# A change to a kernel

A Trainium2 kernel in raw Bass. Each change is traced through the code before it is run; then its result is given, and at the end why.

## The inputs

From the reference program:

~~~python
D_MODEL = 1024
BATCH = 1
SEQ = 1024
DEPTH = 1
DEC_BATCH = 8
DEC_SEQ = 4
PAST_LEN = 2048
PAGE_SIZE = 128
N_HEADS = 8
QK_NOPE = 64
QK_ROPE = 32
V_HEAD = 64
Q_RANK = 384
KV_RANK = 256
CONV_CH = 512
CONV_WIDTH = 31
D_ATT = N_HEADS * V_HEAD
D_MIX = D_ATT + CONV_CH
D_IN = Q_RANK + KV_RANK + QK_ROPE + 2 * CONV_CH
D_FF = 2816
PLE_DIM = 256
ROPE_BASE = 10000.0
EPS = 1e-6
Q_BLOCK = 128
SCALE = (QK_NOPE + QK_ROPE) ** -0.5
NEG_INF = -1e30
kernel_name = 'hymba_mla_conformer_macaron_ple_step'
~~~

The reference program's inputs, by name, type and shape:

~~~text
x_prompt: float32 [1, 1024, 1024]
x_sample: float32 [8, 4, 1024]
cache_ckv: float32 [1, 160, 128, 256]
cache_kpe: float32 [1, 160, 128, 32]
state_conv: float32 [1, 8, 30, 512]
page_table: int32 [8, 16]
p_prompt: float32 [1, 1, 1024, 256]
p_sample: float32 [1, 8, 4, 256]
g_ff1: float32 [1, 1024]
w1_gate: float32 [1, 1024, 2816]
w1_up: float32 [1, 1024, 2816]
w1_down: float32 [1, 2816, 1024]
g_mix: float32 [1, 1024]
w_in: float32 [1, 1024, 1696]
g_q: float32 [1, 384]
w_q_up: float32 [1, 384, 8, 96]
g_kv: float32 [1, 256]
w_uk: float32 [1, 256, 8, 64]
w_uv: float32 [1, 256, 8, 64]
conv_w: float32 [1, 31, 512]
conv_b: float32 [1, 512]
g_cn: float32 [1, 512]
b_cn: float32 [1, 512]
w_o: float32 [1, 1024, 1024]
g_ff2: float32 [1, 1024]
w2_gate: float32 [1, 1024, 2816]
w2_up: float32 [1, 1024, 2816]
w2_down: float32 [1, 2816, 1024]
g_ple: float32 [1, 1024]
w_pg: float32 [1, 1024, 1024]
b_pg: float32 [1, 1024]
w_pp: float32 [1, 256, 1024]
g_final: float32 [1024]
~~~

## The kernel

This version passes the check below. Parts that the changes do not touch are left out, as marked.

~~~python
from contextlib import ExitStack
import concourse.bass as bass
from concourse import mybir
P = 128
D_MODEL, SEQ, DEC_B, DEC_T = 1024, 1024, 8, 4
ROWS = SEQ + DEC_B * DEC_T
NRB = 3
RB = ROWS // NRB
KC = D_MODEL // P
D_FF = 2816
GROUPS = D_FF // (2 * P)
Q_RANK, KV_RANK, ROPE, NOPE, VH = 384, 256, 32, 64, 64
QC, VC = Q_RANK // P, KV_RANK // P
HEADS = 8
PAIRS = HEADS // 2
CONV_CH, TAPS = 512, 31
CC = CONV_CH // P
HIST = TAPS - 1
PAGE, N_PAGES = 128, 16
PAST = PAGE * N_PAGES
TH = HEADS * DEC_T
NEW = DEC_B * DEC_T
QB = SEQ // P
SCALE = (NOPE + ROPE) ** -0.5
EPS = 1e-6
RAW = 2
RING = 6
FFN_SLOTS = GROUPS * 6
WIN_TILES = 14
N_FF1 = 0
N_WIN = N_FF1 + FFN_SLOTS
N_WO = N_WIN + WIN_TILES
N_FF2 = N_WO + KC
N_PLE = N_FF2 + FFN_SLOTS
PLE_ORDER = ["pp0", "g0", "p0", "p1", "p2", "g1", "g2", "g3", "pp1", "g4", "g5", "g6", "g7"]
PLE_RING = {"pp0": 4, "g0": 5, "g1": 0, "g2": 1, "g3": 2, "pp1": 3, "g4": 5, "g5": 0, "g6": 1, "g7": 2}
N_ALL = N_PLE + len(PLE_ORDER)
FF2_RING = N_FF2 % RING
G_FF1, G_MIX, G_FF2, G_PLE, G_FIN = (KC * i for i in range(5))
G_Q = 5 * KC
G_KV = G_Q + QC
G_CN = G_KV + VC
B_CN = G_CN + CC
B_CONV = B_CN + CC
B_PG = B_CONV + CC
W_CONV = B_PG + KC
N_GAINS = W_CONV + CC * TAPS
PW_PE = 0
PW_NOPE = PW_PE + QC * 2 * ROPE
PW_UK = PW_NOPE + QC * P
PW_UV = PW_UK + VC * P
PW_UKT = PW_UV + VC * P
PW = PW_UKT + 2 * KV_RANK
DOWN = NRB * KC
T_FF1 = 0
T_WIN = T_FF1 + 6 * GROUPS
T_FF2 = T_WIN + CC * NRB
T_PLE = T_FF2 + 6 * GROUPS
Y_NORM1 = 0
Y_FF1 = Y_NORM1 + NRB
Y_WIN = Y_FF1 + DOWN * GROUPS + 2
WIN_SINGLES = ([(0, 0), (1, 0), (2, 0), "sum", (3, 0)] + [(j, r) for r in (1, 2) for j in range(4)]
               + [(j, r) for j in (4, 5) for r in range(NRB)])
Y_LAT = Y_WIN + len(WIN_SINGLES)
Y_LN = Y_LAT + 2 * NRB
Y_WO = Y_LN + 2 * NRB
WO_ORDER = ([(o, r) for o in (0, 1) for r in range(NRB)] + [(o, 0) for o in range(2, 8)]
# ... lines 68 to 70 left out
Y_PLE = Y_FF2 + DOWN * GROUPS + NRB
PLE_TILES = [(4 * half + i, r) for half in range(2) for r in range(NRB) for i in range(4)]
C96 = 3
K96 = (KV_RANK + ROPE) // C96
TOK = 256
TILES = PAST // TOK
LAST = 2 * TILES - 1
PPT = TOK // PAGE
LAT = KV_RANK + ROPE
BUFS = 4
LOOP_TAPS = QB
Z_PROJ = 12
class Tally:
    def __init__(self, eng, sem):
        self.eng, self.sem, self.n, self.off = eng, sem, 0, 0
    def hit(self, ins):
        ins.then_inc(self.sem, 1)
        self.n += 1
    def sync(self):
        self.eng.wait_ge(self.sem, self.off + self.n)
def program(nc, wstream, pairw, xT, hist, gains, trig, ident_d, tri_d, smask_d, cache,
            wuv_d, ptab_d, yT, ckvT, kpeT, convp, convs):
    f32, f32r, i32 = mybir.dt.float32, mybir.dt.float32r, mybir.dt.int32
    ALU, ACT, AX = mybir.AluOpType, mybir.ActivationFunctionType, mybir.AxisListType
    ctx = ExitStack()
    def scope():
        return ExitStack()
    def sb(st, name, shape, dt=f32):
        return st.enter_context(nc.sbuf_tensor(name, shape, dt))
    ident = sb(ctx, "ident", [P, P])
    ones = sb(ctx, "ones", [P, P])
    gain = sb(ctx, "gain", [P, N_GAINS])
# ... lines 103 to 120 left out
    SS = sb(zs, "SS", [P, 2, TOK + NEW])
# ... lines 122 to 129 left out
    sqs = sb(zb, "sqs", [P, QC, RB])
    vext = sb(zb, "vext", [P, CC, HIST + SEQ])
    vs = sb(zb, "vs", [P, CC, DEC_B, HIST + DEC_T])
# ... lines 133 to 157 left out
    V = sb(zc, "V", [P, QB, P])
# ... lines 159 to 174 left out
    PT = sb(zo, "PT", [P, 2, 2, SEQ])
    sb(zo, "pad_o2", [P, CC * ROWS - 4 * SEQ + CC * ROWS])
    cacc = sb(zo, "cacc", [P, CC, ROWS])
    zo.close()
    zb.close()
    ps = ctx.enter_context(nc.psum_tensor("ps", [P, 8, 512], f32))
    psf = ps[:, :, :].rearrange("p b n -> p (b n)")
    def sem(name):
        return ctx.enter_context(nc.semaphore(name))
    x_in = [sem(f"x_in{r}") for r in range(NRB)]
    const_in = sem("const_in")
    hist_in = sem("hist_in")
    raw_in = [sem(f"raw_in{i}") for i in range(RAW)]
    ready0 = sem("ready0")
# ... lines 189 to 197 left out
    n32_ready, n_high, n_ready = sem("n32_ready"), sem("n_high"), sem("n_ready")
# ... lines 199 to 210 left out
        sem(n) for n in ("ln_red", "ln_cent", "ln_sq", "ln_root", "ln_scaled", "ln_act", "ln_hi", "ln_lo"))
    c_in = [sem(f"c_in{i}") for i in range(BUFS)]
    c_used = sem("c_used")
    wuv_in = sem("wuv_in")
    lt_ready, lt_done = sem("lt_ready"), sem("lt_done")
    ss_ready, ss_max, ss_exp = sem("ss_ready"), sem("ss_max"), sem("ss_exp")
    pt_ready, pt_done = sem("pt_ready"), sem("pt_done")
    acc_done, olat_ready = sem("acc_done"), sem("olat_ready")
    ot_ready, ot_done = sem("ot_ready"), sem("ot_done")
    out_state = sem("out_state")
    dve_step, act_step = sem("dve_step"), sem("act_step")
    def rows(r):
        return slice(r * RB, (r + 1) * RB)
    def kap(i):
        return i if i < 4 else 4 + 2 * (i - 4)
    def load_tile(eng, n, seqs):
        if n >= BUFS:
            eng.wait_ge(c_used, n - BUFS + 1)
        grp, c = divmod(n, TILES)
        for j in seqs:
            for pg in range(PPT):
                at = (4 * grp + j) * N_PAGES + PPT * c + pg
                page = eng.value_load(ptab[0:1, at:at + 1], min_val=0, max_val=cache.shape[0] - 1)
                eng.dma_start(ctile[n % BUFS][:, j, pg, :], cache[page]).then_inc(c_in[n % BUFS], 16)
    block = ctx.enter_context(nc.Block())
    @block.sync
    def _(sp):
        for r in range(NRB):
            sp.dma_start(h[:, :, rows(r)], xT[:, :, rows(r)]).then_inc(x_in[r], 16)
            if r == 0:
                for s in range(RAW):
                    sp.dma_start(raw[s][:, :], wstream[s]).then_inc(raw_in[s], 16)
                sp.dma_start(gain[:, :], gains).then_inc(const_in, 16)
        sp.dma_start(ident[:, :], ident_d).then_inc(const_in, 16)
        sp.dma_start(tri[:, :], tri_d).then_inc(const_in, 16)
        sp.dma_start(smask[:, :, :], smask_d).then_inc(const_in, 16)
        sp.dma_start(ptab[:, :], ptab_d).then_inc(const_in, 16)
        with sp.Fori(0, (N_WO - RAW) // RAW) as g:
            for s in range(RAW):
# ... lines 250 to 254 left out
        with sp.Fori(1, PAIRS) as p:
            sp.wait_ge(proj_ready, Z_PROJ * p)
            sp.dma_start(pw[:, :], pairw[p]).then_inc(pw_in, 16)
        sp.wait_ge(const_in, 5 * 16)
        sp.wait_ge(proj_ready, Z_PROJ * PAIRS)
        load_tile(sp, 0, (0, 1, 2, 3))
        sp.wait_ge(rope_done, PAIRS)
        load_tile(sp, 1, (0, 1, 2, 3))
        sp.dma_start(wuv[:, :, :], wuv_d).then_inc(wuv_in, 16)
        sp.wait_ge(av_ready, PAIRS * QB)
        for n in range(2, LAST + 1):
            load_tile(sp, n, (0, 1, 2))
        sp.wait_ge(c_used, LAST + 1)
        for s in range(RAW):
            sp.dma_start(raw[(N_WO + s) % RAW][:, :], wstream[N_WO + s]).then_inc(raw_in[(N_WO + s) % RAW], 16)
# ... lines 270 to 278 left out
    def _(pool):
        nc.gpsimd.memset(ones[:, :], 1.0).then_inc(ready0, 1)
        nc.gpsimd.memset(stat[:, 23:24], EPS).then_inc(ready0, 1)
        nc.gpsimd.memset(stat[:, 16:17], 0.0).then_inc(pair_free, 2)
        nc.gpsimd.memset(stat[:, 17:18], 0.0).then_inc(one_free, 4)
        nc.gpsimd.memset(stat[:, 18:19], 0.0).then_inc(proj_free, 4)
        nc.gpsimd.memset(stat[:, 19:20], 0.0).then_inc(s_free, 2)
        nc.gpsimd.memset(stat[:, 20:21], 0.0).then_inc(t4_done, 1)
        nc.gpsimd.memset(stat[:, 21:22], 0.0).then_inc(t5_done, 1)
        nc.gpsimd.memset(stat[:, 22:23], 0.0).then_inc(av_lo, 2)
        pool.wait_ge(n_ready, 2 * NRB)
        nc.gpsimd.memset(vext[:, :, 0:HIST], 0.0).then_inc(ready0, 1)
        for c in range(CC):
            pool.dma_start(vs[:, c, :, 0:HIST], hist[:, c]).then_inc(hist_in, 16)
        pool.wait_ge(lat_norm, 2 * NRB)
        pool.dma_start(ckvT, ckv[:, :, :]).then_inc(out_state, 16)
        pool.wait_ge(kpe_ready, 1)
        pool.dma_start(kpeT, kpe[:, :]).then_inc(out_state, 16)
        pool.wait_ge(hist_in, 16 * CC)
        pool.wait_ge(pair_free, 2 + T_FF2)
        pool.dma_start(convp, vext[:, :, SEQ:SEQ + HIST]).then_inc(out_state, 16)
        for c in range(CC):
            pool.dma_start(convs[:, c], vs[:, c, :, DEC_T:DEC_T + HIST]).then_inc(out_state, 16)
        for r in range(NRB):
            pool.wait_ge(n32_ready, 4 * NRB + r + 1)
            pool.dma_start(yT[:, :, rows(r)], n32[:, :, :]).then_inc(y_out, 16)
        pool.wait_ge(y_out, 16 * NRB)
        pool.wait_ge(out_state, 16 * (3 + CC))
    @block.tensor
    def _(pe):
        def split_product(out, w_h, w_l, x_h, x_l, first, last):
            nc.tensor.matmul(out, w_l, x_h, start=first, stop=False)
            nc.tensor.matmul(out, w_h, x_l, start=False, stop=False)
            return nc.tensor.matmul(out, w_h, x_h, start=False, stop=last)
        def contract(out, ring, r, chunks=KC, src=(n_hi, n_lo), cols=0):
            for c in range(chunks):
                w = slice(cols + c * P, cols + (c + 1) * P)
                last = split_product(out, whi[ring][:, w], wlo[ring][:, w], src[0][:, c, rows(r)],
                                     src[1][:, c, rows(r)], c == 0, c == chunks - 1)
            return last
        def row_sum(y, wait_sem, wait_val, src):
            pe.wait_ge(wait_sem, wait_val)
            pe.wait_ge(one_free, y + 1)
            nc.tensor.matmul(ps[:, 4 + y % 4, 0:RB], ones[:, :], src, start=True, stop=True).then_inc(one_ready, 1)
        def norm_sum(norm, r, y):
            row_sum(y, sq_summed, NRB * norm + r + 1, red[:, :])
        def ffn(n0, t0, y0, norm, ring0):
            t0h = t0 - (CC * NRB if t0 else 0)
            def body(g, first, last):
                def hidden(t):
                    r, f = divmod(t, 2)
                    pe.wait_ge(w_split, 6 * g + (n0 + 2 * f + 1))
                    pe.wait_ge(n_ready, NRB * norm + r + 1)
                    pe.wait_ge(pair_free, 6 * g + (t0 + t + 1))
                    b = 2 * ((t0 + t) % 2)
                    contract(ps[:, b, 0:RB], (ring0 + 2 * f) % RING, r)
                    pe.wait_ge(w_split, 6 * g + (n0 + 2 * f + 2))
                    contract(ps[:, b + 1, 0:RB], (ring0 + 2 * f + 1) % RING, r).then_inc(pair_ready, 1)
                def down_part(o, r, f, y):
                    s = (ring0 + 4 + f) % RING
                    w = slice(o * P, (o + 1) * P)
                    return split_product(ps[:, 4 + y % 4, 0:RB], whi[s][:, w], wlo[s][:, w],
                                         hid_hi[:, f, rows(r)], hid_lo[:, f, rows(r)], f == 0, f == 1)
# ... lines 342 to 378 left out
            body(GROUPS - 1, False, True)
        pe.wait_ge(ready0, 2)
        norm_sum(0, 0, Y_NORM1)
        norm_sum(0, 1, Y_NORM1 + 1)
# ... lines 383 to 394 left out
        for c in range(CC):
            for r in range(NRB):
# ... lines 397 to 403 left out
                if 0 <= x < 2 * NRB:
                    row_sum(y, lat_red, x + 1, sqs[:, 0, :])
                    y += 1
        pe.wait_ge(const_in, 5 * 16)
        with pe.Fori(0, PAIRS) as p:
            pe.wait_ge(pw_in, 16 * p + 16)
            def proj(z, m, n, kc, col, width, rhs, col0=0):
                out = ps[0:m, 4 + z % 4, col0:col0 + n]
                for c in range(kc):
                    last = nc.tensor.matmul(out, pw[:, col + c * width:col + (c + 1) * width], rhs(c),
                                            start=(c == 0), stop=(c == kc - 1))
                return last
            for z in range(3):
                if z == 2:
                    pe.wait_ge(av_lo, QB * p + 2)
                pe.wait_ge(proj_free, Z_PROJ * p + (z + 1))
                proj(z, 2 * ROPE, RB, QC, PW_PE, 2 * ROPE, lambda c: cq[:, c, rows(z)]).then_inc(proj_ready, 1)
# ... lines 421 to 447 left out
            def scores(i):
                for hh in range(2):
                    pe.wait_ge(s_free, 2 * QB * p + (2 * i + hh + 1))
                    w = (i + 1) * P
                    for c in range(0, w, 512):
                        e = min(w, c + 512)
                        last = nc.tensor.matmul(psf[:, hh * 1024 + c:hh * 1024 + e], q[:, hh, i * P:(i + 1) * P],
                                                k[:, hh, c:e], start=True, stop=True)
                    last.then_inc(s_ready, 1)
            def transposes(i):
                for hh in range(2):
                    pe.wait_ge(p_norm, 2 * QB * p + (2 * i + hh + 1))
                    for c in range(0, i + 1, 4):
                        if i < 4:
# ... lines 462 to 464 left out
                        ready, done = ((t4_ready, t4_done), (t5_ready, t5_done))[bank - 4]
                        pe.wait_ge(done, 12 * p + (idx + 1))
                        for j in range(c, min(i + 1, c + 4)):
                            last = nc.tensor.transpose(ps[:, bank, (j - c) * P:(j - c + 1) * P],
                                                       pr[:, i % 2, hh, j * P:(j + 1) * P], ident[:, :])
                        last.then_inc(ready, 1)
            def values(i):
                pe.wait_ge(t4_done, 12 * p + (1 + kap(i + 1)))
                pe.wait_ge(t5_done, 12 * p + (1 + kap(i + 1)))
                pe.wait_ge(av_lo, QB * p + (i + 1))
                for j in range(i + 1):
                    for hh in range(2):
                        last = nc.tensor.matmul(ps[VH * hh:VH * (hh + 1), 6 + i % 2, 0:P],
                                                V[:, j, VH * hh:VH * (hh + 1)], PT[:, i % 2, hh, j * P:(j + 1) * P],
                                                start=(j == 0), stop=(j == i))
                last.then_inc(av_ready, 1)
# ... lines 481 to 488 left out
        def latents_T(n, j):
            x = 4 * n + j
            if x >= 2:
                pe.wait_ge(lt_done, x - 1)
            for pg in range(PPT):
                for c in range(C96):
                    last = nc.tensor.transpose(ps[0:K96, 2 * (x % 2) + pg, c * P:(c + 1) * P],
                                               ctile[n % BUFS][:, j, pg, c * K96:(c + 1) * K96], ident[:, :])
            last.then_inc(lt_ready, 1)
# ... lines 498 to 516 left out
        def sample_probs_T(n):
            pe.wait_ge(ss_exp, n + 1)
            if n:
                pe.wait_ge(pt_done, n)
            for pg in range(PPT):
                last = nc.tensor.transpose(ps[:, 6, pg * P:(pg + 1) * P], SS[:, n % 2, pg * P:(pg + 1) * P],
                                           ident[:, :])
            if n % TILES == TILES - 1:
                last = nc.tensor.transpose(ps[0:NEW, 6, TOK:TOK + P], SS[:, n % 2, TOK:TOK + NEW], ident[:, :])
            last.then_inc(pt_ready, 1)
# ... lines 527 to 544 left out
        def outputs_T(grp):
            pe.wait_ge(olat_ready, grp + 1)
            pe.wait_ge(ot_done, grp + 1)
            for c in range(VC):
                last = nc.tensor.transpose(ps[:, 7, KV_RANK + c * P:KV_RANK + (c + 1) * P], olat[:, c * P:(c + 1) * P],
                                           ident[:, :])
            last.then_inc(ot_ready, 1)
# ... lines 552 to 618 left out
    def _(act):
        step = Tally(act, act_step)
        def high(n, ring, idx=None, add=0):
            act.wait_ge(raw_in[n % RAW], 16 * (n // RAW + 1) + 8 * add)
            nc.scalar.activation(whi[ring][:, :], raw[n % RAW][:, :], ACT.Copy).then_inc(w_hi, 1)
        def squares(norm, r, sem_, val, src=h, dst=sq, ready=sq_ready, summed=sq_summed):
            act.wait_ge(sem_, val)
            kk = NRB * norm + r
            if kk:
                act.wait_ge(summed, kk)
            nc.scalar.activation(dst[:, :, :], src[:, :, rows(r)], ACT.Square).then_inc(ready, 1)
        def norm_high(norm, r):
            act.wait_ge(n32_ready, NRB * norm + r + 1)
            nc.scalar.activation(n_hi[:, :, rows(r)], n32[:, :, :], ACT.Copy).then_inc(n_high, 1)
        def norm_root(norm, r, y, then_high=True):
            act.wait_ge(one_ready, y + 1)
            if norm == 4 and r:
                act.wait_ge(n32_ready, NRB * norm + r)
            nc.scalar.activation(rstd[:, :], ps[:, 4 + y % 4, 0:RB], ACT.Sqrt, scale=1.0 / D_MODEL,
                                 bias=stat[:, 23:24]).then_inc(root, 1)
            if norm < 4 and then_high:
                norm_high(norm, r)
        def ffn(n0, t0, y0, norm, ring0, nexts):
            def body(g, first, last):
                def hidden(t):
                    r, f = divmod(t, 2)
                    act.wait_ge(pair_ready, 6 * g + (t0 + t + 1))
                    act.wait_ge(pair_free, 6 * g + (t0 + t + 1))
                    nc.scalar.activation(gact[:, t % 2, :], ps[:, 2 * ((t0 + t) % 2), 0:RB], ACT.Silu)\
                        .then_inc(act_gate, 1)
                    act.wait_ge(pair_free, 6 * g + (t0 + t + 3))
                    nc.scalar.activation(hid_hi[:, f, rows(r)], prod[:, t % 2, :], ACT.Copy).then_inc(hid_high, 1)
                def next_high(i):
                    if not last:
                        high(n0 + 6 + i, (ring0 + i) % RING, add=6 * g)
                    elif i < len(nexts):
                        high(*nexts[i])
# ... lines 656 to 685 left out
            body(GROUPS - 1, False, True)
        act.wait_ge(ready0, 2)
        high(N_FF1, 0)
        high(N_FF1 + 1, 1)
# ... lines 690 to 700 left out
        def lat_squares(m, r):
            n_src, c = ((cq, QC), (ckv, VC))[m]
            act.wait_ge(one_free, 4 + Y_WIN + WIN_SINGLES.index((4, 2)) + 1)
            if NRB * m + r:
                act.wait_ge(lat_norm, NRB * m + r)
            nc.scalar.activation(sqs[:, 0:c, :], n_src[:, :, rows(r)], ACT.Square).then_inc(lat_sq, 1)
        def gate(c, r):
            t = T_WIN + c * NRB + r
            act.wait_ge(pair_ready, t + 1)
            b = 2 * (t % 2) + 1
            if r < NRB - 1:
                nc.scalar.activation(vext[:, c, HIST + r * RB:HIST + (r + 1) * RB], ps[:, b, 0:RB], ACT.Sigmoid)\
                    .then_inc(act_gate, 1)
            else:
                nc.scalar.activation(vext[:, c, HIST + r * RB:HIST + SEQ], ps[:, b, 0:SEQ - r * RB], ACT.Sigmoid)
                nc.scalar.activation(vs[:, c, :, HIST:HIST + DEC_T],
                                     ps[:, b, SEQ - r * RB:RB].rearrange("p (b t) -> p b t", b=DEC_B), ACT.Sigmoid)\
                    .then_inc(act_gate, 1)
        def lat_root_(x):
            m, r = divmod(x, NRB)
            y = Y_LAT + x
            act.wait_ge(one_ready, y + 1)
            nc.scalar.activation(sqs[:, 1, :], ps[:, 4 + y % 4, 0:RB], ACT.Sqrt, scale=1.0 / (P * (QC, VC)[m]),
                                 bias=stat[:, 23:24]).then_inc(lat_root, 1)
# ... lines 725 to 738 left out
        with act.Fori(0, PAIRS) as p:
            def evac(z, dsts):
                act.wait_ge(proj_ready, Z_PROJ * p + (z + 1))
                for d, s in dsts:
                    last = nc.scalar.activation(d, s, ACT.Copy)
                last.then_inc(proj_free, 1)
# ... lines 745 to 759 left out
            def untile(i):
                for x in range(1 if i < 4 else 2):
                    act.wait_ge(t4_ready, 12 * p + (kap(i) + x + 1))
                    n = min(i + 1, 4) * P
                    nc.scalar.activation(PT[:, i % 2, x, 0:n], ps[:, 4, 0:n], ACT.Copy).then_inc(t4_done, 1)
            def high_av(i):
                act.wait_ge(av_ready, QB * p + (i + 1))
                nc.scalar.activation(n_hi[:, p, i * P:(i + 1) * P], ps[:, 6 + i % 2, 0:P], ACT.Copy).then_inc(av_hi, 1)
            for i in range(QB):
                if i:
                    untile(i - 1)
                for hh in range(2):
                    u = 2 * i + hh
                    act.wait_ge(s_max, 2 * QB * p + (u + 1))
                    w = (i + 1) * P
                    nc.scalar.activation(pr[:, i % 2, hh, 0:w], psf[:, 1024 * hh:1024 * hh + w], ACT.Exp,
# ... lines 776 to 780 left out
            high_av(QB - 1)
        act.wait_ge(const_in, 5 * 16)
        def latents_out(n, j):
            if n >= 2:
                act.wait_ge(ss_ready, n - 1)
            x = 4 * n + j
            act.wait_ge(lt_ready, x + 1)
            b = 2 * (x % 2)
            nc.scalar.activation(ttile[n % 2][:, j, :, :].rearrange("p c (g t) -> p g c t", g=PPT),
                                 ps[0:K96, b:b + 2, 0:C96 * P].rearrange("p g (c t) -> p g c t", c=C96), ACT.Copy)\
                .then_inc(lt_done, 1)
        def probs_out(n):
            act.wait_ge(pt_ready, n + 1)
            if n >= 2:
                act.wait_ge(c_used, n - 1)
            if n % TILES == TILES - 1:
                nc.scalar.activation(PT2[0:NEW, n % 2, PPT, :], ps[0:NEW, 6, TOK:TOK + P], ACT.Copy)
            nc.scalar.activation(PT2[:, n % 2, 0:PPT, :], ps[:, 6, 0:TOK].rearrange("p (g t) -> p g t", g=PPT), ACT.Copy)\
                .then_inc(pt_done, 1)
        def sample_exp(n):
            act.wait_ge(ss_max, n + 1)
            if n >= 2:
                act.wait_ge(pt_ready, n - 1)
                act.wait_ge(acc_done, n - 1)
            m, e, neg = n % 2, (n - 1) % 2, stat[:, 2 + n % 2:3 + n % 2]
            if n % TILES:
                nc.scalar.activation(stat[:, 4 + m:5 + m], stat[:, e:e + 1], ACT.Exp, bias=neg, scale=SCALE)
            w = TOK + (NEW if n % TILES == TILES - 1 else 0)
            nc.scalar.activation(SS[:, m, 0:w], ps[:, 4 + m, 0:w], ACT.Exp, bias=neg, scale=SCALE,
                                 accum_out=stat[:, 6 + m:7 + m]).then_inc(ss_exp, 1)
        act.wait_ge(av_ready, PAIRS * QB)
        load_tile(act, 2, (3,))
        load_tile(act, 3, (3,))
        for n in range(LAST + 3):
            for j in range(4):
                if n <= LAST:
                    latents_out(n, j)
                if j == 1 and n >= 2:
                    probs_out(n - 2)
            if 1 <= n <= LAST + 1:
                sample_exp(n - 1)
            if BUFS <= n + 2 <= LAST:
                load_tile(act, n + 2, (3,))
        act.wait_ge(av_ready, PAIRS * QB + 1)
        nc.scalar.activation(n_hi[:, 0:PAIRS, SEQ:ROWS], ps[:, 6, 0:PAIRS * NEW].rearrange("p (a n) -> p a n", a=PAIRS),
                             ACT.Copy).then_inc(av_hi, 1)
        for r in range(NRB):
            act.wait_ge(ln_cent, r + 1)
            nc.scalar.activation(lnsq[:, :, :], cacc[:, :, rows(r)], ACT.Square).then_inc(ln_sq, 1)
            y = Y_LN + 2 * r + 1
            act.wait_ge(one_ready, y + 1)
            nc.scalar.activation(sqs[:, 2, :], ps[:, 4 + y % 4, 0:RB], ACT.Sqrt, scale=1.0 / CONV_CH,
# ... lines 833 to 838 left out
            act.wait_ge(ln_act, CC * (r + 1))
            nc.scalar.activation(n_hi[:, CC:KC, rows(r)], cacc[:, :, rows(r)], ACT.Copy).then_inc(ln_hi, 1)
        for o in range(KC):
            if o >= RING:
                act.wait_ge(one_ready, Y_WO + NRB * (o - RING + 1))
            high(N_WO + o, (N_WO + o) % RING)
        def wo_y(tile):
            return Y_WO + WO_ORDER.index(tile)
# ... lines 847 to 865 left out
        for i, (o, r) in enumerate(PLE_TILES):
# ... lines 867 to 869 left out
            nc.scalar.activation(gact[:, t % 2, :], ps[:, 2 * (t % 2), 0:RB], ACT.Sigmoid,
                                 bias=gain[:, B_PG + o:B_PG + o + 1]).then_inc(act_gate, 1)
            if i == 2:
                norm_root(3, 2, Y_PLE - 1)
# ... lines 874 to 883 left out
    def _(ve):
        step = Tally(ve, dve_step)
        def low(n, ring, add=0):
            ve.wait_ge(w_hi, n + 1 + add)
            nc.vector.tensor_tensor(wlo[ring][:, :], raw[n % RAW][:, :], whi[ring][:, :].bitcast(f32), ALU.subtract)\
                .then_inc(w_split, 1)
        def norm_sum(norm, r, y):
            ve.wait_ge(sq_ready, NRB * norm + r + 1)
            if y is not None:
                ve.wait_ge(one_ready, y + 1)
            nc.vector.tensor_reduce(red[:, :], sq[:, :, :].rearrange("p c n -> p n c"), AX.X, ALU.add)\
                .then_inc(sq_summed, 1)
        def norm_recip(norm, r):
            ve.wait_ge(root, NRB * norm + r + 1)
            nc.vector.reciprocal(rstd[:, :], rstd[:, :]).then_inc(one_free, 1)
# ... lines 899 to 913 left out
        def add_tile(o, r, y, factor, base=0):
            ve.wait_ge(one_ready, base + (y + 1))
            nc.vector.scalar_tensor_tensor(out=h[:, o, rows(r)], in0=ps[:, 4 + y % 4, 0:RB], scalar=factor,
                                           in1=h[:, o, rows(r)], op0=ALU.mult, op1=ALU.add).then_inc(one_free, 1)
        def ffn(n0, t0, y0, norm, ring0, nexts, g_this, g_next):
            t0h = t0 - (CC * NRB if t0 else 0)
            def body(g, first, last):
                def hidden(t):
                    r, f = divmod(t, 2)
                    ve.wait_ge(act_gate, 6 * g + (t0 + t + 1))
                    nc.vector.tensor_tensor(prod[:, t % 2, :], gact[:, t % 2, :],
                                            ps[:, 2 * ((t0 + t) % 2) + 1, 0:RB], ALU.mult).then_inc(pair_free, 1)
                    ve.wait_ge(hid_high, 6 * g + (t0h + t + 1))
                    nc.vector.tensor_tensor(hid_lo[:, f, rows(r)], prod[:, t % 2, :],
                                            hid_hi[:, f, rows(r)].bitcast(f32), ALU.subtract).then_inc(hid_ready, 1)
                def next_low(i):
                    if not last:
                        low(n0 + 6 + i, (ring0 + i) % RING, 6 * g)
                    elif i < len(nexts):
                        low(*nexts[i])
                def adds(r, lo, hi):
                    for o in range(lo, hi):
                        add_tile(o, r, y0 + KC * r + (r if last else 0) + o, 0.5, DOWN * g)
# ... lines 937 to 973 left out
        norm_sum(0, 0, None)
        ve.wait_ge(const_in, 5 * 16)
        norm_sum(0, 1, Y_NORM1)
        norm_apply(0, 0, Y_NORM1, G_FF1)
# ... lines 978 to 984 left out
        def take(j, r):
            yy = Y_WIN + WIN_SINGLES.index((j, r))
            ve.wait_ge(one_ready, yy + 1)
            dst = (cq[:, j, rows(r)] if j < QC else ckv[:, j - QC, rows(r)] if j < QC + VC else kpe[:, rows(r)])
            src = ps[:, 4 + yy % 4, 0:RB] if j < QC + VC else ps[0:ROPE, 4 + yy % 4, 0:RB]
            nc.vector.tensor_copy(dst, src).then_inc(one_free, 1)
        def lat_sum(m, r):
            ve.wait_ge(lat_sq, NRB * m + r + 1)
            for x in range(1, (QC, VC)[m]):
                last = nc.vector.tensor_tensor(sqs[:, 0, :], sqs[:, 0, :], sqs[:, x, :], ALU.add)
                if x < (QC, VC)[m] - 1:
                    step.hit(last)
                    step.sync()
            last.then_inc(lat_red, 1)
        def lat_apply(m, r):
            src, c, g0 = ((cq, QC, G_Q), (ckv, VC, G_KV))[m]
            yy = Y_LAT + NRB * m + r
            ve.wait_ge(lat_root, NRB * m + r + 1)
            nc.vector.reciprocal(sqs[:, 1, :], sqs[:, 1, :]).then_inc(one_free, 1)
            ve.wait_ge(one_free, 4 + yy + 1)
            for x in range(c):
                last = nc.vector.scalar_tensor_tensor(out=src[:, x, rows(r)], in0=src[:, x, rows(r)],
                                                      scalar=gain[:, g0 + x:g0 + x + 1], in1=sqs[:, 1, :],
                                                      op0=ALU.mult, op1=ALU.mult)
            last.then_inc(lat_norm, 1)
        def glu(c, r):
# ... lines 1011 to 1013 left out
            if r < NRB - 1:
                v = vext[:, c, HIST + r * RB:HIST + (r + 1) * RB]
                nc.vector.tensor_tensor(v, v, ps[:, b, 0:RB], ALU.mult).then_inc(pair_free, 1)
            else:
                v = vext[:, c, HIST + r * RB:HIST + SEQ]
                nc.vector.tensor_tensor(v, v, ps[:, b, 0:SEQ - r * RB], ALU.mult)
                v = vs[:, c, :, HIST:HIST + DEC_T]
                nc.vector.tensor_tensor(v, v, ps[:, b, SEQ - r * RB:RB].rearrange("p (b t) -> p b t", b=DEC_B),
                                        ALU.mult).then_inc(pair_free, 1)
        for tile in WIN_SINGLES:
            if tile == "sum":
# ... lines 1025 to 1052 left out
        S0, S1 = ckv[:, 0, SEQ:ROWS], ckv[:, 1, SEQ:ROWS]
        for dst, src in ((newT[:, 0, :], S0[0:K96]), (newT[0:32, 1, :], S0[K96:P]), (newT[32:64, 1, :], S1[0:32]),
                         (newT[64:K96, 1, :], S1[32:64]), (newT[0:64, 2, :], S1[64:P]),
                         (newT[64:K96, 2, :], kpe[:, SEQ:ROWS])):
            nc.vector.tensor_copy(dst, src)
        nc.vector.tensor_copy(k[NOPE:NOPE + ROPE, 0, :], kpe[:, 0:SEQ])
        nc.vector.tensor_copy(k[NOPE:NOPE + ROPE, 1, :], kpe[:, 0:SEQ]).then_inc(kpe_ready, 1)
        ve.wait_ge(ready0, 3)
        ve.wait_ge(hist_in, 16 * CC)
        per_pair = 3 + 2 + 2 * LOOP_TAPS + 16 * 3
        done_before = step.n
        with ve.Fori(0, PAIRS) as p:
            step.off = per_pair * p
            ve.wait_ge(proj_free, Z_PROJ * p + (4 + 3))
            nc.vector.memset(stat[:, 22:23], 0.0)
            step.hit(nc.vector.stream_shuffle(qsw[:, :], qraw[:, :], swap))
            step.sync()
            step.hit(nc.vector.tensor_tensor(qraw[:, :], qraw[:, :], cs[:, 0, :], ALU.mult))
            step.hit(nc.vector.tensor_tensor(qsw[:, :], qsw[:, :], cs[:, 1, :], ALU.mult))
            step.sync()
            nc.vector.tensor_tensor(q[NOPE:NOPE + ROPE, 0, :], qraw[0:ROPE, :], qsw[0:ROPE, :], ALU.add)
            nc.vector.tensor_tensor(q[NOPE:NOPE + ROPE, 1, :], qraw[ROPE:2 * ROPE, :], qsw[ROPE:2 * ROPE, :],
                                    ALU.add).then_inc(rope_done, 1)
            ve.wait_ge(rope_done, p + 1)
            for hh in range(2):
                step.hit(nc.vector.tensor_copy(qabs[NOPE:K96, 2, :, bass.ds(8 * p + 4 * hh, 4)],
                                               q[NOPE:NOPE + ROPE, hh, SEQ:ROWS].rearrange("p (b t) -> p b t", b=DEC_B)))
            def tap(x):
                w = gain[:, bass.ds(p * TAPS + (W_CONV + x), 1)]
                out_s = cacc[:, p, SEQ:ROWS].rearrange("p (b t) -> p b t", b=DEC_B)
                if x == 0:
                    b = gain[:, bass.ds(p + B_CONV, 1)]
                    step.hit(nc.vector.tensor_scalar(cacc[:, p, 0:SEQ], vext[:, p, 0:SEQ], w, b, ALU.mult, ALU.add))
                    step.hit(nc.vector.tensor_scalar(out_s, vs[:, p, :, 0:DEC_T], w, b, ALU.mult, ALU.add))
                else:
                    step.sync()
                    step.hit(nc.vector.scalar_tensor_tensor(out=cacc[:, p, 0:SEQ], in0=vext[:, p, x:x + SEQ],
                                                            scalar=w, in1=cacc[:, p, 0:SEQ], op0=ALU.mult, op1=ALU.add))
                    step.hit(nc.vector.scalar_tensor_tensor(out=out_s, in0=vs[:, p, :, x:x + DEC_T], scalar=w,
                                                            in1=out_s, op0=ALU.mult, op1=ALU.add))
            def untile(i):
                for x in range(1 if i < 4 else 2):
                    ve.wait_ge(t5_ready, 12 * p + (kap(i) + x + 1))
                    if i < 4:
                        nc.vector.tensor_copy(PT[:, i % 2, 1, 0:(i + 1) * P], ps[:, 5, 0:(i + 1) * P])\
                            .then_inc(t5_done, 1)
                    else:
                        nc.vector.tensor_copy(PT[:, i % 2, x, 512:(i + 1) * P], ps[:, 5, 0:(i - 3) * P])\
                            .then_inc(t5_done, 1)
            def low_av(i):
                ve.wait_ge(av_hi, QB * p + (i + 1))
                nc.vector.tensor_tensor(n_lo[:, p, i * P:(i + 1) * P], ps[:, 6 + i % 2, 0:P],
                                        n_hi[:, p, i * P:(i + 1) * P].bitcast(f32), ALU.subtract).then_inc(av_lo, 1)
            for i in range(QB):
                for hh in range(2):
                    u = 2 * i + hh
                    ve.wait_ge(s_ready, 2 * QB * p + (u + 1))
                    diag = psf[:, 1024 * hh + i * P:1024 * hh + (i + 1) * P]
                    step.hit(nc.vector.tensor_tensor(diag, diag, tri[:, :], ALU.add))
                    step.sync()
                    step.hit(nc.vector.reduce_max(stat[:, u % 4:u % 4 + 1], psf[:, 1024 * hh:1024 * hh + (i + 1) * P], AX.X))
                    step.sync()
                    nc.vector.tensor_scalar(stat[:, 4 + u % 4:5 + u % 4], stat[:, u % 4:u % 4 + 1], -SCALE, None,
                                            ALU.mult).then_inc(s_max, 1)
                if i:
                    untile(i - 1)
                tap(i)
                for hh in range(2):
                    u = 2 * i + hh
                    ve.wait_ge(s_free, 2 * QB * p + (2 + u + 1))
                    step.hit(nc.vector.reciprocal(stat[:, 12 + u % 4:13 + u % 4], stat[:, 8 + u % 4:9 + u % 4]))
                    step.sync()
                    w = (i + 1) * P
                    nc.vector.tensor_scalar(pr[:, i % 2, hh, 0:w], pr[:, i % 2, hh, 0:w],
                                            stat[:, 12 + u % 4:13 + u % 4], None, ALU.mult).then_inc(p_norm, 1)
                if i:
                    low_av(i - 1)
            untile(QB - 1)
            low_av(QB - 1)
            assert step.n - done_before == per_pair, (step.n - done_before, per_pair)
        step.off = 0
        step.n = done_before + per_pair * PAIRS
        step.sync()
        taps = [(c, x) for x in range(LOOP_TAPS, TAPS) for c in range(CC)]
        written = [0] * CC
        def convolve(n):
            for c, x in taps[:n]:
                w = gain[:, W_CONV + c * TAPS + x:W_CONV + c * TAPS + x + 1]
                if written[c]:
                    ve.wait_ge(dve_step, written[c])
                step.hit(nc.vector.scalar_tensor_tensor(out=cacc[:, c, 0:SEQ], in0=vext[:, c, x:x + SEQ], scalar=w,
                                                        in1=cacc[:, c, 0:SEQ], op0=ALU.mult, op1=ALU.add))
                out_s = cacc[:, c, SEQ:ROWS].rearrange("p (b t) -> p b t", b=DEC_B)
                step.hit(nc.vector.scalar_tensor_tensor(out=out_s, in0=vs[:, c, :, x:x + DEC_T], scalar=w,
                                                        in1=out_s, op0=ALU.mult, op1=ALU.add))
                written[c] = step.n
            del taps[:n]
        def sample_max(n):
            m, e = n % 2, (n - 1) % 2
            ve.wait_ge(ss_ready, n + 1)
            bank = ps[:, 4 + m, :]
            w = TOK
            if n % TILES == TILES - 1:
                w += NEW
                step.hit(nc.vector.tensor_tensor(bank[:, TOK:w], bank[:, TOK:w], smask[:, n // TILES, :], ALU.add))
                step.sync()
            if n >= 1:
                ve.wait_ge(ss_exp, n)
            if n % TILES:
                step.hit(nc.vector.reduce_max(stat[:, 10:11], bank[:, 0:w], AX.X))
                step.sync()
                step.hit(nc.vector.tensor_tensor(stat[:, m:m + 1], stat[:, 10:11], stat[:, e:e + 1], ALU.max))
            else:
                step.hit(nc.vector.reduce_max(stat[:, m:m + 1], bank[:, 0:w], AX.X))
            step.sync()
            nc.vector.tensor_scalar(stat[:, 2 + m:3 + m], stat[:, m:m + 1], -SCALE, None, ALU.mult).then_inc(ss_max, 1)
        def accumulate(n):
            m, e = n % 2, (n - 1) % 2
            ve.wait_ge(c_used, n + 1)
            alpha, total, before = (stat[:, x:x + 1] for x in (4 + m, 8 + m, 8 + e))
            if n % TILES:
                step.hit(nc.vector.scalar_tensor_tensor(out=total, in0=before, scalar=alpha,
                                                        in1=stat[:, 6 + m:7 + m], op0=ALU.mult, op1=ALU.add))
                nc.vector.scalar_tensor_tensor(out=olat[:, :], in0=olat[:, :], scalar=alpha, in1=ps[:, 7, 0:KV_RANK],
                                               op0=ALU.mult, op1=ALU.add).then_inc(acc_done, 1)
            else:
                step.hit(nc.vector.tensor_copy(total, stat[:, 6 + m:7 + m]))
                nc.vector.tensor_copy(olat[:, :], ps[:, 7, 0:KV_RANK]).then_inc(acc_done, 1)
            ve.wait_ge(acc_done, n + 1)
            if n % TILES == TILES - 1:
                step.sync()
                step.hit(nc.vector.reciprocal(stat[:, 12:13], total))
                step.sync()
                nc.vector.tensor_scalar(olat[:, :], olat[:, :], stat[:, 12:13], None, ALU.mult).then_inc(olat_ready, 1)
        def take_outputs(grp):
            ve.wait_ge(ot_ready, grp + 2)
            nc.vector.tensor_copy(olatT[:, :, grp, :], ps[:, 7, KV_RANK:2 * KV_RANK].rearrange("p (c n) -> p c n", c=VC))\
                .then_inc(ot_done, 1)
        ve.wait_ge(ot_ready, 1)
        nc.vector.tensor_copy(ckvnew[:, :], ps[0:NEW, 7, KV_RANK:2 * KV_RANK]).then_inc(ot_done, 1)
        for n in range(LAST + 3):
            convolve(3)
            if 1 <= n <= LAST + 1:
                sample_max(n - 1)
            convolve(3)
            if n == TILES + 2:
                take_outputs(0)
            if n >= 2:
                accumulate(n - 2)
        take_outputs(1)
        assert not taps
        ve.wait_ge(av_hi, PAIRS * QB + 1)
        nc.vector.tensor_tensor(n_lo[:, 0:PAIRS, SEQ:ROWS], ps[:, 6, 0:PAIRS * NEW].rearrange("p (a n) -> p a n", a=PAIRS),
                                n_hi[:, 0:PAIRS, SEQ:ROWS].bitcast(f32), ALU.subtract).then_inc(av_lo, 1)
        step.sync()
        for r in range(NRB):
            c = cacc[:, :, rows(r)]
            for m in range(2):
                y = Y_LN + 2 * r + m
                if m == 0:
                    src = c
                    if r:
                        ve.wait_ge(ln_lo, r)
                else:
                    ve.wait_ge(ln_sq, r + 1)
                    src = lnsq[:, :, :]
                nc.vector.tensor_reduce(sqs[:, 0, :], src.rearrange("p c n -> p n c"), AX.X, ALU.add).then_inc(ln_red, 1)
                ve.wait_ge(one_ready, y + 1)
                if m == 0:
# ... lines 1222 to 1226 left out
                else:
                    ve.wait_ge(ln_root, r + 1)
                    nc.vector.reciprocal(sqs[:, 2, :], sqs[:, 2, :]).then_inc(one_free, 1)
                    ve.wait_ge(one_free, 4 + y + 1)
                    nc.vector.tensor_tensor(c, c, sqs[:, 2:3, :].broadcast_to([P, CC, RB]), ALU.mult)\
# ... lines 1232 to 1237 left out
        def wo_y(tile):
            return Y_WO + WO_ORDER.index(tile)
# ... lines 1240 to 1287 left out
def kernel(x_prompt, x_sample, cache_ckv, cache_kpe, state_conv, page_table, p_prompt, p_sample,
# ... lines 1289 to 1295 left out
    def A(x):
        return np.asarray(x)
    def by_chunk(v):
        return A(v).reshape(-1, P).T
    def cols(w):
        w = A(w)
        kk, nn = w.shape[0] // P, w.shape[1] // P
        return w.reshape(kk, P, nn, P).transpose(2, 1, 0, 3).reshape(nn, P, kk * P)
    def ffn_slots(wg, wu, wd):
        g, u, d = cols(wg[0]), cols(wu[0]), A(wd[0]).reshape(-1, P, D_MODEL)
        s = np.stack([g[0::2], u[0::2], g[1::2], u[1::2], d[0::2], d[1::2]], axis=1)
        return s.reshape(-1, P, 1024)
# ... lines 1308 to 1339 left out
    pos = np.concatenate([np.arange(SEQ), np.tile(PAST + np.arange(DEC_T), DEC_B)]).astype(f)
    ang = (pos[:, None] * inv[None, :]).astype(f).T
    cos, sin = np.cos(ang), np.sin(ang)
    trig = np.stack([np.tile(np.concatenate([cos, cos]), (2, 1)), np.tile(np.concatenate([-sin, sin]), (2, 1))], axis=1)
# ... lines 1344 to 1359 left out
    for name, a in ins.items():
        a = np.ascontiguousarray(a)
        arrays[f"in_{name}"] = a
        args.append(nc.dram_tensor(f"in_{name}", a.shape, mybir.dt.from_np(a.dtype), kind="ExternalInput").ap())
    for name, shape in outs.items():
        args.append(nc.dram_tensor(f"out_{name}", shape, mybir.dt.float32, kind="ExternalOutput").ap())
    program(nc, *args)
    r = run_bass_kernel_spmd(nc, [arrays], core_ids=[0]).results[0]
    def rowsT(a):
        return a.transpose(2, 1, 0).reshape(ROWS, -1)
# ... lines 1370 to 1376 left out
~~~

## The check

Each version is built for the chip and then run in the instruction-level simulator with its race detector on. The run must end, and the outputs must be finite and agree with the reference within bounds. A version can fail by a data race, a semaphore race, a deadlock, NaN or inf, wrong values, a read of memory that it has not written, or a refusal by the build. The simulator fills memory that was never written with NaN and refuses most reads of bytes that still belong to an earlier tile.

## Change 1, to the kernel above

~~~diff
--- before.py
+++ after.py
@@ -78,7 +78,7 @@
 PPT = TOK // PAGE
 LAT = KV_RANK + ROPE
 BUFS = 4
-LOOP_TAPS = QB
+POOL_FIRST = 8
 Z_PROJ = 12
 class Tally:
     def __init__(self, eng, sem):
@@ -219,16 +219,24 @@
     ot_ready, ot_done = sem("ot_ready"), sem("ot_done")
     out_state = sem("out_state")
     dve_step, act_step = sem("dve_step"), sem("act_step")
+    pool_tap = sem("pool_tap")
     def rows(r):
         return slice(r * RB, (r + 1) * RB)
     def kap(i):
         return i if i < 4 else 4 + 2 * (i - 4)
-    def load_tile(eng, n, seqs):
+    def tap_operands(c, x):
+        def by_seq(a):
+            return a.rearrange("p (b t) -> p b t", b=DEC_B)
+        flat = sqs[:, :, :].rearrange("p c n -> p (c n)")
+        return (((cacc[:, c, 0:SEQ], vext[:, c, bass.ds(x, SEQ)], flat[:, 0:SEQ]),
+                 (by_seq(cacc[:, c, SEQ:ROWS]), vs[:, c, :, bass.ds(x, DEC_T)], by_seq(flat[:, SEQ:ROWS]))),
+                gain[:, bass.ds(x + (W_CONV + c * TAPS), 1)], gain[:, B_CONV + c:B_CONV + c + 1])
+    def load_tile(eng, n, seqs, pages=range(PPT)):
         if n >= BUFS:
             eng.wait_ge(c_used, n - BUFS + 1)
         grp, c = divmod(n, TILES)
         for j in seqs:
-            for pg in range(PPT):
+            for pg in pages:
                 at = (4 * grp + j) * N_PAGES + PPT * c + pg
                 page = eng.value_load(ptab[0:1, at:at + 1], min_val=0, max_val=cache.shape[0] - 1)
                 eng.dma_start(ctile[n % BUFS][:, j, pg, :], cache[page]).then_inc(c_in[n % BUFS], 16)
@@ -299,6 +307,28 @@
         pool.dma_start(convp, vext[:, :, SEQ:SEQ + HIST]).then_inc(out_state, 16)
         for c in range(CC):
             pool.dma_start(convs[:, c], vs[:, c, :, DEC_T:DEC_T + HIST]).then_inc(out_state, 16)
+        def pool_tap_(c, x, done):
+            both, w, b = tap_operands(c, x)
+            if isinstance(x, int) and x == 0:
+                for acc, src, _ in both:
+                    last = nc.gpsimd.tensor_scalar(acc, src, w, b, ALU.mult, ALU.add)
+                last.then_inc(pool_tap, 1)
+                return
+            pool.wait_ge(pool_tap, done)
+            for _, src, product in both:
+                last = nc.gpsimd.tensor_scalar(product, src, w, None, ALU.mult)
+            last.then_inc(pool_tap, 1)
+            pool.wait_ge(pool_tap, done + 1)
+            for acc, _, product in both:
+                last = nc.gpsimd.tensor_tensor(acc, acc, product, ALU.add)
+            last.then_inc(pool_tap, 1)
+        for x in range(POOL_FIRST):
+            pool_tap_(1, x, 2 * x - 1)
+        for c in (2, 3):
+            pool_tap_(c, 0, 0)
+        with pool.Fori(1, TAPS) as x:
+            for c in (2, 3):
+                pool_tap_(c, x, 4 * x + (2 * POOL_FIRST - 1 + 2 - 4 + 2 * (c - 2)))
         for r in range(NRB):
             pool.wait_ge(n32_ready, 4 * NRB + r + 1)
             pool.dma_start(yT[:, :, rows(r)], n32[:, :, :]).then_inc(y_out, 16)
@@ -817,10 +847,10 @@
                     latents_out(n, j)
                 if j == 1 and n >= 2:
                     probs_out(n - 2)
+                if j % 2 and BUFS <= n + 1 <= LAST:
+                    load_tile(act, n + 1, (3,), (j // 2,))
             if 1 <= n <= LAST + 1:
                 sample_exp(n - 1)
-            if BUFS <= n + 2 <= LAST:
-                load_tile(act, n + 2, (3,))
         act.wait_ge(av_ready, PAIRS * QB + 1)
         nc.scalar.activation(n_hi[:, 0:PAIRS, SEQ:ROWS], ps[:, 6, 0:PAIRS * NEW].rearrange("p (a n) -> p a n", a=PAIRS),
                              ACT.Copy).then_inc(av_hi, 1)
@@ -1059,7 +1089,7 @@
         nc.vector.tensor_copy(k[NOPE:NOPE + ROPE, 1, :], kpe[:, 0:SEQ]).then_inc(kpe_ready, 1)
         ve.wait_ge(ready0, 3)
         ve.wait_ge(hist_in, 16 * CC)
-        per_pair = 3 + 2 + 2 * LOOP_TAPS + 16 * 3
+        per_pair = 3 + 2 + 16 * 3
         done_before = step.n
         with ve.Fori(0, PAIRS) as p:
             step.off = per_pair * p
@@ -1077,19 +1107,6 @@
             for hh in range(2):
                 step.hit(nc.vector.tensor_copy(qabs[NOPE:K96, 2, :, bass.ds(8 * p + 4 * hh, 4)],
                                                q[NOPE:NOPE + ROPE, hh, SEQ:ROWS].rearrange("p (b t) -> p b t", b=DEC_B)))
-            def tap(x):
-                w = gain[:, bass.ds(p * TAPS + (W_CONV + x), 1)]
-                out_s = cacc[:, p, SEQ:ROWS].rearrange("p (b t) -> p b t", b=DEC_B)
-                if x == 0:
-                    b = gain[:, bass.ds(p + B_CONV, 1)]
-                    step.hit(nc.vector.tensor_scalar(cacc[:, p, 0:SEQ], vext[:, p, 0:SEQ], w, b, ALU.mult, ALU.add))
-                    step.hit(nc.vector.tensor_scalar(out_s, vs[:, p, :, 0:DEC_T], w, b, ALU.mult, ALU.add))
-                else:
-                    step.sync()
-                    step.hit(nc.vector.scalar_tensor_tensor(out=cacc[:, p, 0:SEQ], in0=vext[:, p, x:x + SEQ],
-                                                            scalar=w, in1=cacc[:, p, 0:SEQ], op0=ALU.mult, op1=ALU.add))
-                    step.hit(nc.vector.scalar_tensor_tensor(out=out_s, in0=vs[:, p, :, x:x + DEC_T], scalar=w,
-                                                            in1=out_s, op0=ALU.mult, op1=ALU.add))
             def untile(i):
                 for x in range(1 if i < 4 else 2):
                     ve.wait_ge(t5_ready, 12 * p + (kap(i) + x + 1))
@@ -1116,7 +1133,6 @@
                                             ALU.mult).then_inc(s_max, 1)
                 if i:
                     untile(i - 1)
-                tap(i)
                 for hh in range(2):
                     u = 2 * i + hh
                     ve.wait_ge(s_free, 2 * QB * p + (2 + u + 1))
@@ -1133,18 +1149,23 @@
         step.off = 0
         step.n = done_before + per_pair * PAIRS
         step.sync()
-        taps = [(c, x) for x in range(LOOP_TAPS, TAPS) for c in range(CC)]
+        taps = ([(0, x) for x in range(POOL_FIRST)]
+                + [(c, x) for x in range(POOL_FIRST, TAPS) for c in (0, 1)])
         written = [0] * CC
         def convolve(n):
             for c, x in taps[:n]:
-                w = gain[:, W_CONV + c * TAPS + x:W_CONV + c * TAPS + x + 1]
                 if written[c]:
                     ve.wait_ge(dve_step, written[c])
-                step.hit(nc.vector.scalar_tensor_tensor(out=cacc[:, c, 0:SEQ], in0=vext[:, c, x:x + SEQ], scalar=w,
-                                                        in1=cacc[:, c, 0:SEQ], op0=ALU.mult, op1=ALU.add))
-                out_s = cacc[:, c, SEQ:ROWS].rearrange("p (b t) -> p b t", b=DEC_B)
-                step.hit(nc.vector.scalar_tensor_tensor(out=out_s, in0=vs[:, c, :, x:x + DEC_T], scalar=w,
-                                                        in1=out_s, op0=ALU.mult, op1=ALU.add))
+                elif c == 1:
+                    ve.wait_ge(pool_tap, 2 * POOL_FIRST - 1)
+                both, w, b = tap_operands(c, x)
+                for acc, src, _ in both:
+                    if x:
+                        last = nc.vector.scalar_tensor_tensor(out=acc, in0=src, scalar=w, in1=acc, op0=ALU.mult,
+                                                              op1=ALU.add)
+                    else:
+                        last = nc.vector.tensor_scalar(acc, src, w, b, ALU.mult, ALU.add)
+                step.hit(last)
                 written[c] = step.n
             del taps[:n]
         def sample_max(n):
@@ -1191,10 +1212,10 @@
         ve.wait_ge(ot_ready, 1)
         nc.vector.tensor_copy(ckvnew[:, :], ps[0:NEW, 7, KV_RANK:2 * KV_RANK]).then_inc(ot_done, 1)
         for n in range(LAST + 3):
-            convolve(3)
+            convolve(1 + n % 2)
             if 1 <= n <= LAST + 1:
                 sample_max(n - 1)
-            convolve(3)
+            convolve(2 - n % 2)
             if n == TILES + 2:
                 take_outputs(0)
             if n >= 2:
@@ -1205,6 +1226,7 @@
         nc.vector.tensor_tensor(n_lo[:, 0:PAIRS, SEQ:ROWS], ps[:, 6, 0:PAIRS * NEW].rearrange("p (a n) -> p a n", a=PAIRS),
                                 n_hi[:, 0:PAIRS, SEQ:ROWS].bitcast(f32), ALU.subtract).then_inc(av_lo, 1)
         step.sync()
+        ve.wait_ge(pool_tap, 2 * POOL_FIRST - 1 + 2 * (2 * TAPS - 1))
         for r in range(NRB):
             c = cacc[:, :, rows(r)]
             for m in range(2):
~~~

### Trace

1. The hunks in order.
- `LOOP_TAPS` gives way to `POOL_FIRST = 8`.
- New semaphore `pool_tap`. `tap_operands` names `cacc`, `vext`, `vs`, `gain` and a flat view of `sqs` as product scratch. `load_tile` gains `pages`.
- GpSimd runs taps 0..7 of channel 1 and all 31 taps of channels 2 and 3, counting on `pool_tap`.
- ScalarE loads sequence 3 one page at a time, for tile `n + 1` instead of `n + 2` (`c_used`, `c_in`, `ctile`).
- `per_pair` loses `2 * LOOP_TAPS`.
- `tap` and its call leave the VectorE pair loop (`dve_step`).
- `taps` and `convolve` cover channel 0 and taps 8..30 of channel 1, one hit per tap.
- `convolve(3)` twice becomes `1 + n % 2` and `2 - n % 2`.
- VectorE waits on `pool_tap` before the layer norm.

2. `pool_tap` counts. Channel 1: tap 0 gives 1. Tap 1 waits 1, multiplies (2), waits 2, adds (3). Tap 7 waits 13 and ends at 15 = `2 * POOL_FIRST - 1`, the VectorE wait under `elif c == 1`. Tap 0 of channels 2 and 3 gives 16 and 17. In the loop `done` = 4x + 13 + 2(c − 2): x = 1 gives 17 and 19, x = 15 gives 73 and 75, x = 30 gives 133 and 135, ending at 137. The final wait is 15 + 2·61 = 137. Every wait equals the running total, so each is reachable.

3. Can the two unwaited tap-0 calls confuse a wait? Increments 15, 16 and 17 have no wait between them, but all come from one engine. The Trainium skill, "TensorE: Matmul & The Clock Gate", lists GpSimd's queue as strict FIFO per Q7 core. These are elementwise operations in which each core keeps its own 16 partitions, so each core finishes the add before the next tap, and 15 belongs to the last add of channel 1. The same per-core order covers the first instruction of each `both` pair, which carries no increment.

4. Operands on GpSimd. All are SBUF, fp32, 128 partitions, none in PSUM. The flat `sqs` has 3·352 = 1056 = `ROWS` columns, so `[0:1024]` and `[1024:1056]` fit exactly. At x = 30, `vext` is read over 30..1054 of 1054 columns and `vs` over 30..34 of 34. The weight for c = 3, x = 30 is column `W_CONV` + 123, the last of `N_GAINS`. Whether the builder accepts a register-offset pointer scalar on GpSimd, the Trainium skill does not say, and the verdict does not lean on it.

5. Who wrote the sources? `vext[:, :, 0:HIST]` is GpSimd's own memset, which increments `ready0`; GpSimd never waits for 3, but it waits for `lat_norm`, `kpe_ready` and `pair_free` in between and each core reads its own partitions. `vs` history is covered by `pool.wait_ge(hist_in, 16 * CC)`. The twelve `glu` tiles bring `pair_free` to 2 + 66 + 12 = 80 = `2 + T_FF2`, which is waited for. `gain` is covered through VectorE's `const_in` wait ahead of `lat_norm`. `cacc[:, c]` is first written by tap 0, before any add.

6. Is `sqs` free as scratch? Its earlier printed users end with `lat_apply`, whose last instruction increments `lat_norm`, and `pool.wait_ge(lat_norm, 2 * NRB)` and `pool.wait_ge(kpe_ready, 1)` precede the taps. Its next printed writer is `tensor_reduce(sqs[:, 0, :], ...)` in the layer norm, behind the wait for 137. ScalarE's Sqrt into `sqs[:, 2, :]` follows `ln_cent` and `one_ready`. No printed line of the attention uses `sqs`.

7. When is `cacc` written now? Before, tap 0 of channel p ran in pair p, after `proj_free` and `s_ready`. Now channels 1, 2 and 3 are written soon after `pair_free` reaches 80. `cacc` lives in the overlay `zo`, placed by `pad_o2`, so the question is whether its bytes still serve another buffer then. The allocations around it are left out, so the overlap cannot be formed. The printed lines show only that channel 0 was already written in pair 0, and that `pad_o2` is sized to put `cacc` 2·4·1056 columns past the start of `PT`, clear of it.

8. VectorE tallies. The pair loop hits 3 times for the rope, 2 for `qabs` and 16·(2 + 1) for the softmax, 53 in all, equal to `per_pair`. The removed `step.sync()` in `tap` ordered only `cacc`: the following reciprocal still has `ve.wait_ge(s_free, ...)` and its own sync, and the `qabs` hits are absorbed by the next sync in the softmax.

9. `convolve`. The list has 8 + 23·2 = 54 taps; `LAST` = 15 gives 18 trips of 3, so `assert not taps` holds. Trip 0 runs (0,0), (0,1), (0,2), each later one waiting on `written[0]`. Trip 2 ends with (0,8); trip 3 opens with (1,8), which waits for `pool_tap` 15. One hit now covers two instructions: the Trainium skill, "PSUM — Partial Sum Buffer", calls VectorE's queue strict FIFO, and the hit sits on the later instruction. GpSimd's waits need nothing from the decode loop, so no cycle forms.

10. ScalarE's loads. Tiles 4..15 are loaded at n = 3..14, page 0 at j = 1 and page 1 at j = 3, the same tiles and the same 8 × 16 per tile on `c_in`. At trip n the wait is `c_used >= n - 2`, meaning tile n − 3 is consumed. That needs `probs_out(n - 3)`, issued in trip n − 1, so nothing later on ScalarE is required: n = 3 needs 1, n = 14 needs 12. The slot `(n + 1) % 4` last held tile n − 3, whose DMAs had all landed. TensorE needs tile n + 1 first for `latents_T(n + 1)`; the loads at j = 1 and j = 3 wait on `latents_out(n, j)`, which does not need tile n + 1. TensorE's loop order is left out.

11. Weighing. The counts of 15, 137, 53 and 54 agree, shapes are in bounds, and no printed line shows a certain fault. The riskiest new access is GpSimd's use of `sqs` as scratch, closed by `pool.wait_ge(kpe_ready, 1)` at the front and the wait for 137 at the back. Possible but unshown are an overlay clash on early `cacc` writes and a build refusal of the GpSimd loop operands. The forecast is a pass.

Verdict before the run: it passes the check (chance of passing: 62 in 100).

### Result

The version failed with a data race.

~~~text
RaceCondition: Single-core race (core 0)
READ(vext) without proper synchronization with prior op WRITE(vext) which is Pool instruction #14, but this READ is only synchronized with Pool instructions through #8.
Prior Instruction I-1568 :  PL Memset wait:S[n_ready]>=6 out=[dt.float32@vext_set:[[4216, 128], [1054, 4], [1, 30]]] mode=Const constant=0  update:S[ready0]++1
Current Instruction I-1584 :  PL TensorScalarPtr out=[dt.float32@cacc_set+1056:[[4224, 128], [1, 1024]]] in=[dt.float32@vext_set+1054:[[4216, 128], [1, 1024]], dt.float32@gain_set+96:[[189, 128], [1, 1]], dt.float32@gain_set+54:[[189, 128], [1, 1]]] op0=AluOpType.mult reverse0=False op1=AluOpType.add reverse1=False apply_transpose=False is_tensor_scalar_addr=False is_scalar_tensor_tensor=False is_tensor_tensor_scan=False negate_second_output=False 
~~~

## Trying a fix

The prior operation is GpSimd's memset of `vext[:, :, 0:HIST]` (Pool #14, I-1568), which raises `ready0`. The current one, I-1584, is tap 0 of channel 1: `nc.gpsimd.tensor_scalar(acc, src, w, b, ...)` reads `vext` from offset 1054, so its first 30 columns are those memset bytes. GpSimd's waits reach its own instructions only through #8; no wait between these two counts #14, since `lat_norm`, `kpe_ready`, `hist_in` and `pair_free` are raised elsewhere. VectorE, the former reader, has `ve.wait_ge(ready0, 3)`; the new `pool_tap_` calls on GpSimd have none. A repair must make GpSimd await the third `ready0` increment. One wait beside `hist_in`, ahead of every tap, covers channels 1 to 3; the later accumulator and scratch dependences already wait on `pool_tap`.

~~~diff
--- before.py
+++ after.py
@@ -304,4 +304,5 @@
         pool.dma_start(kpeT, kpe[:, :]).then_inc(out_state, 16)
         pool.wait_ge(hist_in, 16 * CC)
+        pool.wait_ge(ready0, 3)
         pool.wait_ge(pair_free, 2 + T_FF2)
         pool.dma_start(convp, vext[:, :, SEQ:SEQ + HIST]).then_inc(out_state, 16)
~~~

The three printed `ready0` increments come from the memsets of `ones`, `stat[:, 23:24]` and `vext`, all issued before the new wait, so 3 is reachable and includes instruction #14. No count on `pool_tap` moves. The remaining risk is a fault hidden behind this one, likely an overlay clash of early `cacc` writes or the shifted ScalarE loads, whose TensorE side is left out. The traced counts favour a pass. Chance of passing: 85 in 100.

The patched version passed the check.

The pass confirms the cause; the patched version was not run on a chip. The patch cures the race and keeps the whole change. Placed beside `hist_in`, the wait also precedes the `convp` and `convs` DMAs, which read no zeroed column. The words "raised elsewhere" are false in part: GpSimd's own `stat[:, 16:17]` memset raises `pair_free` by 2, and GpSimd issues the `hist_in` DMAs. Neither increment signals the memset of `vext`. The word "must" is too strong as well: a chain through another semaphore that leads back to the memset would also do.

## Why change 1 failed

As the message shows, the check asks for a semaphore chain from the write to this read, although both run on GpSimd. Before the change VectorE read those columns, behind its own `ready0` wait.

Harm on a chip is unsettled. The Trainium skill, "GPSIMD Engine Reference", says consecutive Pool instructions are no barrier, and the stale reads that it reports are across cores. Here each core rereads its own partitions, so the check is stricter than that measurement.

The trace in hindsight. Step 5 saw the gap and closed it wrongly: "GpSimd never waits for 3, but it waits for `lat_norm`, `kpe_ready` and `pair_free` in between and each core reads its own partitions". It assumed that unrelated waits imply the memset's completion, and that per-core queue order makes a write visible to a later read. Following each semaphore back would have shown no chain in the printed lines: VectorE's wait for `ready0` 3 comes after `.then_inc(kpe_ready, 1)`, and TensorE and ScalarE wait for 2.

Step 3 uses the queue order for something else and holds: the `pool_tap` increments, all on elementwise operations of GpSimd, come in program order, so 16 and 17 come after 15 and cannot stand in for it. The patched version keeps the unwaited tap-0 calls and passes. In this check that order does not replace a wait before GpSimd reads what it wrote itself. Step 11's "no printed line shows a certain fault" is false, and it ranked `sqs` as riskiest. The counts 15, 137, 53 and 54 hold. The `cacc` overlay clash and the build refusal of the GpSimd loop operands did not show in the patched version.

To carry over. When a read moves to another engine, list the waits that guarded it on the old engine and find each, or a chain that gives the same order, on the new one. In this check that holds even when the new engine is the writer itself: a GpSimd read of a GpSimd memset needs a wait on the increment of the memset or of a later compute instruction of GpSimd, a chain that leads back to one of them, or an explicit drain of GpSimd between the two.
